# A change to a kernel

A Trainium2 kernel in Tile. Each change is traced through the code before it is run; then its result is given, and at the end why.

## The inputs

From the reference program:

~~~python
D_MODEL = 1024
BATCH = 1
SEQ = 256
DEPTH = 2
D_FF = 2752
HEAD_DIM = 64
HEAD_SLOTS = 16
NUM_BUCKETS = 32
T5_MAX_EXACT = 16
T5_MAX_DIST = 128
Q_BLOCK = 128
GATHER_Q_BLOCK = 32
RMS_EPS = 1e-6
NEG_INF = -1e30
MLA_HEADS = 8
MLA_NOPE = 64
MLA_ROPE = 32
MLA_V = 64
MLA_Q_LORA = 256
MLA_KV_LORA = 128
ROPE_THETA = 10000.0
NSA_HEADS = 8
NSA_GROUPS = 2
NSA_HPG = NSA_HEADS // NSA_GROUPS
NSA_CMP_LEN = 32
NSA_CMP_STRIDE = 16
NSA_CMP_HID = 256
NSA_SLC_BLOCK = 64
NSA_SLC_TOP = 8
NSA_WINDOW = 512
NSA_FORCED = 1e6
DIL_PAIRS = ((128, 1), (512, 4), (2048, 16))
DIL_HPG = 4
DIL_SLOTS = len(DIL_PAIRS) * DIL_HPG
MOBA_HEADS = 4
MOBA_BLOCK = 256
MOBA_TOP = 3
EV_SPLITS = (MLA_Q_LORA, MLA_KV_LORA, MLA_ROPE, NSA_HEADS * HEAD_DIM) + (NSA_GROUPS * HEAD_DIM,) * 6 + (3 * NSA_HEADS,)
EV_COLS = sum(EV_SPLITS)
EV_OUT = MLA_HEADS * MLA_V + NSA_HEADS * HEAD_DIM
OD_SPLITS = (DIL_SLOTS * HEAD_DIM,) * 3 + (MOBA_HEADS * HEAD_DIM,) * 3
OD_COLS = sum(OD_SPLITS)
def setup_inputs(seed: int = 0) -> dict:
    key = jax.random.key(seed)
    keys = iter(jax.random.split(key, 32))
    def nrm(shape, scale):
        return jax.random.normal(next(keys), shape, jnp.float32) * scale
    return {
        'x': nrm((BATCH, SEQ, D_MODEL), 1.0),
        'c': nrm((BATCH, D_MODEL), 1.0),
        't5_bias': nrm((NUM_BUCKETS, HEAD_SLOTS), 0.5),
        'ada_w': nrm((DEPTH, D_MODEL, 9 * D_MODEL), D_MODEL ** -0.5),
        'ada_b': nrm((DEPTH, 9 * D_MODEL), 0.02),
        'norm_g': 1.0 + nrm((DEPTH, 3, D_MODEL), 0.05),
        'ffn_w_in': nrm((DEPTH, 2, D_MODEL, 2 * D_FF), D_MODEL ** -0.5),
        'ffn_w_out': nrm((DEPTH, 2, D_FF, D_MODEL), D_FF ** -0.5),
        'ev_w_in': nrm((N_EVEN, D_MODEL, EV_COLS), D_MODEL ** -0.5),
        'ev_w_out': nrm((N_EVEN, EV_OUT, D_MODEL), EV_OUT ** -0.5),
        'mla_q_norm_g': 1.0 + nrm((N_EVEN, MLA_Q_LORA), 0.05),
        'mla_kv_norm_g': 1.0 + nrm((N_EVEN, MLA_KV_LORA), 0.05),
        'mla_w_uq': nrm((N_EVEN, MLA_Q_LORA, MLA_HEADS * (MLA_NOPE + MLA_ROPE)), MLA_Q_LORA ** -0.5),
        'mla_w_ukv': nrm((N_EVEN, MLA_KV_LORA, MLA_HEADS * (MLA_NOPE + MLA_V)), MLA_KV_LORA ** -0.5),
        'mla_qk_g': 1.0 + nrm((N_EVEN, 2, MLA_NOPE + MLA_ROPE), 0.05),
        'nsa_cmp_pe': nrm((N_EVEN, 2, NSA_CMP_LEN, HEAD_DIM), 0.1),
        'nsa_cmp_w1': nrm((N_EVEN, 2, NSA_CMP_LEN * HEAD_DIM, NSA_CMP_HID), (NSA_CMP_LEN * HEAD_DIM) ** -0.5),
        'nsa_cmp_w2': nrm((N_EVEN, 2, NSA_CMP_HID, HEAD_DIM), NSA_CMP_HID ** -0.5),
        'nsa_qk_g': 1.0 + nrm((N_EVEN, 2, HEAD_DIM), 0.05),
        'od_w_in': nrm((N_ODD, D_MODEL, OD_COLS), D_MODEL ** -0.5),
        'od_w_out': nrm((N_ODD, OD_OUT, D_MODEL), OD_OUT ** -0.5),
        'dil_qk_g': 1.0 + nrm((N_ODD, 2, HEAD_DIM), 0.05),
        'moba_qk_g': 1.0 + nrm((N_ODD, 2, HEAD_DIM), 0.05),
    }
def setup_inputs(seed=0):
    import zlib
    import numpy as np
    out = dict(_drawn_inputs(seed))
    spreads = {}
    factors = {'mla_q_norm_g': 8.0,
     'mla_kv_norm_g': 4.141,
     'mla_qk_g': 8.0,
     'nsa_cmp_pe': 4.83,
     'nsa_qk_g': 8.0,
     'dil_qk_g': 8.0,
     'moba_qk_g': 8.0}
    for name, (base, spread) in spreads.items():
        noise = np.random.default_rng([zlib.crc32(name.encode()), seed]).standard_normal(out[name].shape)
        drawn = base * np.exp(spread * noise) if base else spread * noise
        out[name] = jnp.asarray(drawn.astype(out[name].dtype))
    for name, factor in factors.items():
        out[name] = (out[name] * factor).astype(out[name].dtype)
    return out
~~~

## The kernel

This version passes the check below. Parts that the changes do not touch are left out, as marked.

~~~python
import math
from contextlib import ExitStack
import numpy as np
import concourse.bass as bass
import concourse.tile as tile
from concourse import mybir
from concourse._compat import with_exitstack
F32 = mybir.dt.float32
I32 = mybir.dt.int32
F32R = mybir.dt.float32r
AF = mybir.ActivationFunctionType
OP = mybir.AluOpType
AX = mybir.AxisListType
S = 256
D = 1024
DFF = 2752
EPS = 1e-6
NEG = -1e30
NS = 8
XN = 3
SLOT = 2048
HLN = 4
CP_ID, CP_MASK, CP_MC, CP_ROPE, CP_ONE, CP_FOLD, CP_SEL, CP_HM, CP_NEG, CP_W = 0, 128, 384, 416, 544, 576, 640, 768, 776, 806
NROW = 49
NCOPY = 32
R_N, R_D, R_M = 37, 41, 45
# ... lines 27 to 36 left out
):
    nc = tc.nc
    V, A, G, T = nc.vector, nc.scalar, nc.gpsimd, nc.tensor
    def AP(src, off, dims):
        return bass.AP(tensor=src.tensor, offset=src.offset + off, ap=[list(d) for d in dims])
    const = ctx.enter_context(tc.tile_pool(name="const", bufs=1))
    slots = ctx.enter_context(tc.tile_pool(name="slots", bufs=NS))
    hl = ctx.enter_context(tc.tile_pool(name="hl", bufs=HLN))
    keep = ctx.enter_context(tc.tile_pool(name="keep", bufs=1))
    small = ctx.enter_context(tc.tile_pool(name="small", bufs=4))
    psum = ctx.enter_context(tc.tile_pool(name="psum", bufs=4, space=bass.MemoryType.PSUM))
    dram = ctx.enter_context(tc.tile_pool(name="dram", bufs=1, space=bass.MemoryType.DRAM))
    ctx.enter_context(tc.manual_schedule())
    def acc():
        return psum.tile([128, 512], F32, tag="acc", name="acc")
    def wps():
        return psum.tile([128, 512], F32, tag="w", name="wps")
    jobs, tiles, done_flags = [], {}, []
# ... lines 55 to 57 left out
    def add_job(name, parts):
        index[name] = len(jobs)
        jobs.append((name, parts))
        done_flags.append(False)
    live = []
    def pump():
        while nxt[0] < len(jobs):
# ... lines 65 to 74 left out
            t = slots.tile([128, SLOT], F32, name="slot")
# ... lines 76 to 80 left out
    def take(name):
        assert name in tiles, name
        front[0] = max(front[0], index[name])
        return tiles[name]
    def done(name):
        done_flags[index[name]] = True
        tiles.pop(name)
        pump()
# ... lines 89 to 93 left out
    def add_piece(name, src, dst, rows, cols, last):
        pieces.append((name, src, dst, rows, cols, last, phase[0]))
    owed = []
    def settle():
        while owed:
            owed.pop(0)()
    def prep(later=False):
        if npre[0] >= len(pieces):
            return False
        name, src, dst, rows, cols, last, ph = pieces[npre[0]]
        if name not in tiles:
            return False
        if extra["live"] < extra["n"] and ph == extra["phase"]:
            pool = extra["pool"]
            extra["live"] += 1
        elif len(ready) - extra["live"] < HLN:
            pool = hl
        else:
            return False
        npre[0] += 1
        w = src(take(name))
        h = pool.tile([128, 1024], F32R, tag="H", name="H")
        l = pool.tile([128, 1024], F32R, tag="L", name="L")
        hv, lv = dst(h[0:rows, 0:cols]), dst(l[0:rows, 0:cols])
        A.activation(hv, w, AF.Copy)
        def rest():
            V.tensor_tensor(lv, w, hv.bitcast(F32), op=OP.subtract)
            if last:
                done(name)
        ready.append((h, l, pool))
        if later:
            owed.append(rest)
        else:
            rest()
        return True
    def piece(i):
        settle()
        while len(ready) <= i:
            if not prep():
                bg_next()
        return ready[i][0:2]
    def pop(n=1):
        for _ in range(n):
            if ready.pop(0)[2] is not hl:
                extra["live"] -= 1
        while prep():
            pass
    def mm3(o, sh, sl, wh, wl, start, stop):
        T.matmul(o, lhsT=sh, rhs=wh, start=start, stop=False)
        T.matmul(o, lhsT=sh, rhs=wl, start=False, stop=False)
        T.matmul(o, lhsT=sl, rhs=wh, start=False, stop=stop)
    def ada_job(i, s):
        for jh in range(2):
            add_job(("ada", i, s, jh), [(
                lambda t: t[:, 0:2048].rearrange("p (j c) -> p j c", j=4),
                AP(ada_w, i * D * 9 * D + jh * 4 * 9 * D + s * 512, [[8 * 9 * D, 128], [9 * D, 4], [1, 512]]))])
    WI = 2 * DFF
    ident_dst = lambda v: v
    def ab_job(f, c, kh):
        i, w = divmod(f, 2)
        base = (i * 2 + w) * D * WI
        width = 512 if c < 5 else 192
        nk = 2 if c < 5 else 4
        parts = []
        for s in range(2):
            parts.append((
                lambda t, s=s: t[:, s * nk * width:(s + 1) * nk * width].rearrange("p (k c) -> p k c", k=nk),
                AP(ffn_w_in, base + kh * nk * 128 * WI + s * DFF + c * 512,
                   [[WI, 128], [128 * WI, nk], [1, width]])))
        add_job(("ab", f, c, kh), parts)
    def o_job(f, u):
        i, w = divmod(f, 2)
        ob = (i * 2 + w) * DFF * D
        if u < 10:
            add_job(("o", f, u), [(
                lambda t: t[:, 0:2048].rearrange("p (k c) -> p k c", k=2),
                AP(ffn_w_out, ob + u * 256 * D, [[D, 128], [128 * D, 2], [1, D]]))])
        else:
            add_job(("o", f, 10), [
                (lambda t: t[:, 0:1024], AP(ffn_w_out, ob + 2560 * D, [[D, 128], [1, D]])),
                (lambda t: t[0:64, 1024:2048], AP(ffn_w_out, ob + 2688 * D, [[D, 64], [1, D]]))])
    def u_piece(f, u, kp):
        c, h = divmod(u, 2)
        n = 256 if u < 10 else 192
        width = 512 if c < 5 else 192
        nk = 2 if c < 5 else 4
        kh, kk = divmod(2 * kp, nk)
        add_piece(("ab", f, c, kh),
                  lambda t: t[:, 0:2 * nk * width].rearrange("p (s k c) -> p k s c", s=2, k=nk)
                  [:, kk:kk + 2, :, 256 * h:256 * h + n],
                  lambda v: v.rearrange("p (k s c) -> p k s c", k=2, s=2), 128, 4 * n,
                  (h == 1 or u == 10) and kk + 2 == nk)
    def o_piece(f, u, ft):
        rows = 64 if (u, ft) == (10, 1) else 128
        add_piece(("o", f, u), lambda t: t[0:rows, 1024 * ft:1024 * ft + 1024], ident_dst, rows, 1024, ft == 1)
    def ffn_stream(f, ada, first=None):
        ada = list(ada)
        n = len(ada)
        share = [0, 0] + [n * c // 4 for c in range(5)] if first else [n * c // 5 for c in range(6)] + [n]
        phase[0] = f
        for c in range(6):
            for kh in range(4 if c < 5 else 2):
                if c == 0 and kh == 2 and first:
                    first()
                ab_job(f, c, kh)
            if c:
                o_job(f, 2 * c - 1)
            o_job(f, 2 * c)
            if f == 0 and c == 2:
                add_job("bias", lambda: write_bias())
            for a in ada[share[c]:share[c + 1]]:
                ada_job(*a)
        for u in range(11):
            if u == 0 and first:
                for uu in range(2):
                    for kp in range(2):
                        u_piece(f, uu, kp)
                for uu in range(2):
                    for kp in range(2, 4):
                        u_piece(f, uu, kp)
            elif not (u == 1 and first):
                for kp in range(4):
                    u_piece(f, u, kp)
# ... lines 217 to 222 left out
    def norm_ada(n):
        i, b = divmod(n, 3)
        return [(i, 6 * b + s) for s in (0, 2, 1, 3)]
    def gate_ada(n):
        i, b = divmod(n, 3)
        return [(i, 6 * b + s) for s in (4, 5)]
# ... lines 229 to 231 left out
    plan_ada = {"f0": gate_ada(0) + norm_ada(1) + norm_ada(2)[0:2], "ev": gate_ada(1) + norm_ada(2)[2:4],
                "f1": gate_ada(2) + norm_ada(3) + norm_ada(4), "f2": gate_ada(3) + norm_ada(5),
                "od": gate_ada(4), "f3": gate_ada(5)}
    ffn_stream(0, plan_ada["f0"], first=lambda: [ada_job(*a) for a in norm_ada(0)[2:4]])
    phase[0] = -1
    EVC = (((0, 0, 416), (416, 928, 384)), ((0, 416, 512), (512, 1312, 408)))
# ... lines 238 to 268 left out
    for q in range(6):
        for kh in range(2):
            add_job(("odi", q, kh), [(
                lambda t: t[:, 0:2048].rearrange("p (k c) -> p k c", k=4),
                AP(od_w_in, kh * 512 * 3072 + (0, 1, 2, 4, 5, 3)[q] * 512, [[3072, 128], [128 * 3072, 4], [1, 512]]))])
            if q in (1, 3) and kh == 0:
                ada_job(*od_ada.pop(0))
            for k in range(2):
# ... lines 277 to 286 left out
    xs = [keep.tile([128, D], F32, name=f"x{t}") for t in range(2)]
    cact = const.tile([128, 8], F32, name="cact")
    craw = const.tile([128, 8], F32, name="craw")
    cp = const.tile([128, CP_W], F32, name="cp")
    es0 = ExitStack()
    fp0 = es0.enter_context(tc.tile_pool(name="ffn0", bufs=2))
    setup_cm = tc.tile_pool(name="setup", bufs=1)
    setup = setup_cm.__enter__()
    rows = [setup.tile([n, 128], F32, name=f"rows{r}") for r, n in enumerate((72, 72, 48, NROW))]
# ... lines 296 to 303 left out
    w2 = const.tile([128, 2, 2, 64], F32, name="w2")
    ropeg = const.tile([128, 2, 32], F32, name="ropeg")
    vec = [const.tile([128, n], F32, name=f"vec{r}") for r, n in enumerate((72, 72, 48, NROW))]
    ones = const.tile([128, 1], F32, name="ones")
    onesr = const.tile([128, 128], F32R, name="onesr")
    V.memset(ones, 1.0)
    bias_c = const.tile([128, 2, 8, 15], F32, name="bias_c")
    scr = dram.tile([24, NCOPY, 384], F32, name="scr")
    t5x = setup.tile([33, 16], F32, name="t5x")
    t5r = setup.tile([128, 16], F32, name="t5r")
    t5d = setup.tile([128, 4, 8], F32, name="t5d")
    rb = setup.tile([16, 4, 384], F32, name="rb")
    oh = setup.tile([33, 1536], F32, name="oh")
    ohw = setup.tile([128, 496], F32, name="ohw")
# ... lines 318 to 338 left out
    def vcol(r):
        return vec[3][:, r:r + 1]
# ... lines 341 to 343 left out
    def write_bias():
        for b0, k, h0, nh in ((0, 0, 8, 8), (8, 1, 0, 4), (12, 2, 4, 4), (16, 3, 8, 4), (20, 0, 12, 4)):
            nc.sync.dma_start(scr[b0:b0 + nh],
                              rb[h0:h0 + nh, k, None, :].to_broadcast([nh, NCOPY, 384]))
    pump()
    A.activation(cact, craw, AF.Silu)
    V.memset(onesr.bitcast(F32), 1.0)
    def rsqrt(r, v, n):
        t = small.tile([128, 32], F32, tag="rs", name="rs")[0:r.shape[0], 0:n]
        V.tensor_scalar(r.bitcast(I32), v.bitcast(I32), -0.5, float(0x5f3759df - 2 ** 22 - 2 ** 31), op0=OP.mult, op1=OP.add)
        for _ in range(3):
            if n == 1:
                V.scalar_tensor_tensor(t, r, v, r, op0=OP.mult, op1=OP.mult)
            else:
                V.tensor_tensor(t, r, r, op=OP.mult)
                V.tensor_tensor(t, t, v, op=OP.mult)
            V.scalar_tensor_tensor(r, t, 1.5, r, op0=OP.subtract, op1=OP.mult)
    def half_mean(v, m):
        V.tensor_scalar(v, v, 0.5 / m, 0.5 * EPS, op0=OP.mult, op1=OP.add)
    modS, modG, gates = {}, {}, {}
    def ada_steps(i, s, factor, eng):
        b, q = divmod(s, 6)
        n = 3 * i + b
        st = []
        first = n == 0 and q < 4
        def part(jh):
            w = take(("ada", i, s, jh))[:, 0:2048].rearrange("p (j c) -> p j c", j=4)
            c4 = cact[:, 4 * jh:4 * jh + 4]
            if jh == 0:
                st.extend(small.tile([128, 512], F32, tag="ada", name="ada", bufs=3) for _ in range(1))
                if q >= 4:
                    G.memset(st[0], 0.0)
                    G.dma_start(st[0][0:1, :], AP(ada_b, i * 9 * D + s * 512, [[512, 1], [1, 512]]))
            if eng is V:
                a = st[0]
                for j in range(3 if first else 4):
                    if jh == 0 and j == 0 and q < 4:
                        V.tensor_scalar(a, w[:, j], c4[:, j:j + 1], None, op0=OP.mult)
                    else:
                        V.scalar_tensor_tensor(a, w[:, j], c4[:, j:j + 1], a, op0=OP.mult, op1=OP.add)
                if first:
                    if jh == 0:
                        st.append(acc())
                    for c in range(4):
                        T.matmul(st[1][:, c:c + 1], lhsT=w[:, 3, 128 * c:128 * c + 128], rhs=c4[:, 3:4],
                                 start=jh == 0 and c == 0, stop=False, skip_group_check=True)
            else:
                G.tensor_tensor(w, w, c4[:, :, None].to_broadcast([128, 4, 512]), op=OP.mult)
                G.tensor_tensor(w[:, 0:2], w[:, 0:2], w[:, 2:4], op=OP.add)
                if jh == 0 and q < 4:
                    G.tensor_tensor(st[0], w[:, 0], w[:, 1], op=OP.add)
                else:
                    G.tensor_tensor(w[:, 0], w[:, 0], w[:, 1], op=OP.add)
                    G.tensor_tensor(st[0], st[0], w[:, 0], op=OP.add)
            done(("ada", i, s, jh))
        def finA():
            if q >= 4:
                st.extend(keep.tile([128, 512], F32R, tag="ytmp", name="ahl", bufs=2) for _ in range(2))
                A.activation(st[1], st[0], AF.Copy)
                owed.append(lambda: V.tensor_tensor(st[2], st[0], st[1].bitcast(F32), op=OP.subtract))
        def finB():
            settle()
            ps = st[1] if first else wps()
            if q >= 4:
                if q == 4:
                    gates[n] = keep.tile([128, D], F32, tag="gate", name="gate", bufs=1)
                for z in range(2):
                    T.matmul(ps, lhsT=onesr, rhs=st[1 + z], start=z == 0, stop=z == 1)
                A.activation(gates[n][:, (q - 4) * 512:(q - 3) * 512], ps, AF.Copy, scale=factor)
                return
            for c in range(4):
                T.matmul(ps[:, c:c + 1], lhsT=st[0][:, 128 * c:128 * c + 128], rhs=ones,
                         start=c == 0 and not first, stop=c == 3, skip_group_check=True)
            bcol = vec[i][:, 4 * s:4 * s + 4]
            c0 = 4 * (q % 2)
            if q < 2:
                if n not in modS:
                    modS[n] = const.tile([128, 8], F32, name=f"modS{n}")
                V.tensor_tensor(modS[n][:, c0:c0 + 4], ps[:, 0:4], bcol, op=OP.add)
            else:
                if n not in modG:
                    modG[n] = const.tile([128, 8], F32, name=f"modG{n}")
                o = modG[n][:, c0:c0 + 4]
                V.scalar_tensor_tensor(o, ps[:, 0:4], 1.0, bcol, op0=OP.add, op1=OP.add)
                V.tensor_tensor(o, o, vec[2][:, 8 * n + c0:8 * n + c0 + 4], op=OP.mult)
        return [lambda: part(0), lambda: part(1)], finA, finB
    bgq, fins, tick = [], [], [0]
    def bg_fill(lst, eng=V):
        for i, s in lst:
            n = 3 * i + s // 6
            parts, fa, fb = ada_steps(i, s, 1.0 if n % 3 == 1 else 0.5, eng)
            def last(p=parts[1], fa=fa, fb=fb):
                p()
                fins.append((tick[0] + 1, fa))
                fins.append((tick[0] + 2, fb))
            bgq.append((index["ada", i, s, 0], parts[0]))
            bgq.append((index["ada", i, s, 1], last))
    def due(force=False):
        while fins and (force or fins[0][0] <= tick[0]):
            fins.pop(0)[1]()
    def bg(n=2):
        tick[0] += 1
        due()
        lim = index[pieces[npre[0]][0]] if npre[0] < len(pieces) else len(jobs)
        while bgq and n > 0 and bgq[0][0] < lim:
            n -= 1
            bgq.pop(0)[1]()
    def bg_next():
        if len(fins) > 1:
            due(True)
        bgq.pop(0)[1]()
    def bg_flush():
        while bgq:
            bg_next()
        due(True)
    def xtile():
        return keep.tile([128, 1152], F32, tag="xn", name="xn", bufs=3)
    def norm_scale(t, v):
        r = small.tile([128, 1], F32, tag="nr", name="nr")
        rsqrt(r, v, 1)
        xn = xtile()[:, 0:D]
        V.tensor_scalar(xn, xs[t], r, None, op0=OP.mult)
        return xn
    def norm_T(n, two, y, bank):
        yH, yL = y
        yts = []
        for z, (t, q, xn) in enumerate(two):
            ps = bank()
            yt = keep.tile([128, 4, 128], F32, tag="ytmp", name="ytmp", bufs=2)
            for k in range(4):
                T.transpose(ps[:, 128 * k:128 * k + 128], xn[:, (4 * q + k) * 128:(4 * q + k + 1) * 128], ident)
            for k in range(4):
                kk = 4 * q + k
                src = ps[:, 128 * k:128 * k + 128]
                g, sh = modG[n][:, kk:kk + 1], modS[n][:, kk:kk + 1]
                if z == 0:
                    V.tensor_scalar(yt[:, k], src, g, sh, op0=OP.mult, op1=OP.add)
                else:
                    A.activation(yt[:, k], src, AF.Identity, bias=sh, scale=g)
            yts.append(yt)
        for yt, (t, q, _) in zip(yts, two):
            qs, tsl = slice(4 * q, 4 * q + 4), slice(128 * t, 128 * t + 128)
            A.activation(yH[:, qs, tsl], yt, AF.Copy)
            V.tensor_tensor(yL[:, qs, tsl], yt, yH[:, qs, tsl].bitcast(F32), op=OP.subtract)
    def new_y():
        return tuple(keep.tile([128, 8, S], F32R, tag=f"y{z}", name=f"y{z}", bufs=1) for z in range(2))
    def ybuf(z, dtype=F32):
        return keep.tile([128, 2048], dtype, tag=f"y{z}", name=f"yb{z}", bufs=1)
    def residual(t, o, gate, last):
        ss = small.tile([128, 2], F32, tag="ss", name="ss")
        v = small.tile([128, 2], F32, tag="nv", name="nv")
        for h in range(2):
            sl = slice(512 * h, 512 * h + 512)
            tmp = keep.tile([128, 512], F32, tag="ytmp", name="rtmp", bufs=2)
# ... lines 498 to 507 left out
    class Block:
        def __init__(self, o, n):
            self.o, self.n, self.last = o, n, n == 5
            self.y = None
            self.xn = [None, None]
        def res(self, t):
            v = residual(t, self.o, gates[self.n], self.last)
            if not self.last:
                self.xn[t] = norm_scale(t, v)
        def tr(self, t):
            if self.last:
                return
            if self.y is None:
                self.y = new_y()
            norm_T(self.n + 1, [(t, q, self.xn[t]) for q in range(2)], self.y, wps)
    cnt = [0]
    def evac(dst, src):
        cnt[0] += 1
        if cnt[0] % 2:
            A.activation(dst, src, AF.Copy)
        else:
            V.tensor_copy(dst, src)
    def scaled_evac(dst, src, scale):
        cnt[0] += 1
        if cnt[0] % 2:
            A.activation(dst, src, AF.Identity, scale=scale)
        else:
            V.tensor_scalar(dst, src, scale, None, op0=OP.mult)
    def split_evac(dst, src):
        A.activation(dst[0], src, AF.Copy)
        V.tensor_tensor(dst[1], src, dst[0].bitcast(F32), op=OP.subtract)
    def ffn(f, blk, ada, begin=None):
# ... lines 540 to 542 left out
        with (es0 if f == 0 else ExitStack()) as es:
            fp = fp0 if f == 0 else es.enter_context(tc.tile_pool(name=f"ffn{f}", bufs=2))
            st = {}
            def more():
                extra.update(pool=es.enter_context(tc.tile_pool(name=f"hl{f}", bufs=XN)), n=XN, phase=f)
            o = None
            def mmU(ab, t, kp, m, h, l):
                yH, yL = blk.y
                for kk in range(2):
                    k = 2 * kp + kk
                    tsl = slice(128 * t, 128 * t + 128)
                    sl = slice(kk * 2 * m, (kk + 1) * 2 * m)
                    mm3(ab[:, 0:2 * m], yH[:, k, tsl], yL[:, k, tsl], h[:, sl], l[:, sl], k == 0, k == 7)
            def silu(u, ab, m):
                g = []
                for t in range(2):
                    s = fp.tile([128, 256], F32, tag="s", name="s", bufs=2)
                    A.activation(s[:, 0:m], ab[t][:, 0:m], AF.Silu)
                    gt = fp.tile([128, 256], F32, tag="g", name="g", bufs=4)
                    V.tensor_tensor(gt[:, 0:m], s[:, 0:m], ab[t][:, m:2 * m], op=OP.mult)
                    g.append(gt)
                st[u] = g
            def TT(u, ts):
                m = 256 if u < 10 else 192
                g = st[u]
                if ts[0] == 0:
                    st[u, "T"] = fp.tile([128, 2, 2, S], F32R, tag="gT", name="gT", bufs=3)
                gT = st[u, "T"]
                ps = wps()
                for ft in range(2):
                    mm = min(128, m - 128 * ft)
# ... lines 574 to 584 left out
            def O(u, t, ft, h, l, qs=(0, 1)):
                mm = 64 if (u, ft) == (10, 1) else 128
                gT = st[u, "T"]
                tsl = slice(128 * t, 128 * t + 128)
                for q in qs:
                    sl = slice(512 * q, 512 * q + 512)
                    mm3(o[t][q], gT[0:mm, 0, ft, tsl], gT[0:mm, 1, ft, tsl], h[0:mm, sl], l[0:mm, sl],
                        u == 0 and ft == 0, u == 10 and ft == 1)
            u0 = 0
            if begin:
# ... lines 595 to 598 left out
                late_setup()
                o = [[acc(), acc()] for _ in range(2)]
                TT(0, (0, 1))
                for ft in range(2):
# ... lines 603 to 609 left out
            for u in range(u0, 11):
                m = 256 if u < 10 else 192
                ab = [wps(), wps()]
                if u == 0:
                    for kp in range(4):
                        mmU(ab[0], 0, kp, m, *piece(kp))
                    blk.tr(1)
                    for kp in range(4):
                        mmU(ab[1], 1, kp, m, *piece(0))
                        pop()
                    o = [[acc(), acc()] for _ in range(2)]
                else:
                    for kp in range(4):
# ... lines 623 to 629 left out
                bg(2)
                if begin and u == 8:
                    setup_cm.__exit__(None, None, None)
                    more()
# ... lines 634 to 658 left out
    def attention(ap, units, fill=lambda i: None):
        n = len(units)
        nbmax = max(len(u["br"]) for u in units)
        st = {}
        def s0(i):
            u = units[i]
            st[i] = []
            for qT, kT, _, _ in u["br"]:
                ps = wps()
                T.matmul(ps[:, 0:128], lhsT=qT[:, 0:128], rhs=kT[:, 0:128], start=True, stop=True)
                T.matmul(ps[:, 128:384], lhsT=qT[:, 128:256], rhs=kT[:, 0:256], start=True, stop=True)
                st[i].append(ps)
        def logits(i):
            u = units[i]
            s = xtile().rearrange("p (b c) -> p b c", b=3)
            nm = small.tile([128, 3, 2], F32, tag="nm", name="nm")
# ... lines 675 to 680 left out
            if u.get("joint", False):
                nj = small.tile([128, 2], F32, tag="nj", name="nj")
# ... lines 683 to 685 left out
        def exps(i):
            s, nm = st[i]
            den = small.tile([128, 3, 2], F32, tag="den", name="den")
            for b in range(len(units[i]["br"])):
                for q, c0, c1 in ((0, 0, 128), (1, 128, 384)):
                    A.activation(s[:, b, c0:c1], s[:, b, c0:c1], AF.Exp, scale=-1.0, bias=nm[:, b, q:q + 1],
                                 accum_out=den[:, b, q:q + 1])
            st[i] = (s, den)
        def scale(i):
# ... lines 695 to 697 left out
            rd = small.tile([128, 3, 2], F32, tag="rd", name="rd")
# ... lines 699 to 710 left out
        def turns(i):
            p, _ = st[i]
            pss = []
            for b in range(len(units[i]["br"])):
                ps = acc()
                for q in range(3):
                    T.transpose(ps[:, 128 * q:128 * q + 128], p[:, b, 128 * q:128 * q + 128], ident)
                pss.append(ps)
            st[i] = pss
        def out_of(i):
            pt = ap.tile([128, nbmax, 384], F32, tag="PT", name="PT", bufs=2)
            for b, ps in enumerate(st[i]):
                if b == 2:
                    V.tensor_copy(pt[:, b, :], ps[:, 0:384])
                else:
                    A.activation(pt[:, b, :], ps[:, 0:384], AF.Copy)
            st[i] = pt
        def s3(i):
            pair = [(units[j], st.pop(j), j % 2) for j in (i - 1, i)]
            o = acc()
            first = True
            if "extra" in units[i]:
                units[i]["extra"](o)
                first = False
            nb = len(units[i]["br"])
            for b in range(nb):
                for z in range(2):
                    for u, pt, hp in pair:
                        v = u["br"][b][3]
                        T.matmul(o[64 * hp:64 * hp + 64, 128 * z:256], lhsT=v[z], rhs=pt[:, b, 256 * z:256 + 128 * z],
                                 start=first and b == 0 and z == 0, stop=b == nb - 1 and z == 1,
                                 skip_group_check=True)
            st["o"] = (units[i]["dst"], o)
        def s4():
            if "o" in st:
                d, o = st.pop("o")
                split_evac(d() if callable(d) else d, o[:, 0:256])
# ... lines 748 to 750 left out
        for i in range(n + 2):
            last = 1 <= i <= n
            if i >= 3 and i % 2 == 1:
                s3(i - 2)
            if last:
# ... lines 756 to 769 left out
    def out_proj(oT, nj, n):
        o = [[acc(), acc()] for _ in range(2)]
        blk = Block(o, n)
        def mm(t, j, h, l, qr=(0, 1)):
            tsl = slice(128 * t, 128 * t + 128)
            sh, sl = oT(j)
            for q in qr:
                qs = slice(512 * q, 512 * q + 512)
                mm3(o[t][q], sh[:, tsl], sl[:, tsl], h[:, qs], l[:, qs], j == 0, j == nj - 1)
# ... lines 779 to 796 left out
    def load_bias(dst, b0):
        for a in range(0, 128, NCOPY):
            G.dma_start(dst[a:a + NCOPY], AP(scr, b0 * NCOPY * 384 + 127 - a,
                                             [[383, NCOPY], [NCOPY * 384, dst.shape[1]], [1, 256]]))
    def even(blk, ada):
        bg_fill(ada, G)
        with tc.tile_pool(name="ev", bufs=1) as ep:
            vn = [ep.tile([128, 2, 128], F32, name=f"vn{t}") for t in range(2)]
            vml = [ep.tile([128, 8, 64], F32, name=f"vml{t}") for t in range(2)]
            qT = ep.tile([128, 4, S], F32, name="qTn")
            kZ = ep.tile([128, 2, 2, S], F32, name="kZ")
            gt = ep.tile([128, 2, 24], F32, name="gt")
            VB = ep.tile([128, 4, 2, 64], F32, name="VB")
            PcT = ep.tile([128, S], F32, name="PcT")
            hs = ep.tile([32, 2, 256], F32, name="hs")
            hT = ep.tile([128, 2, 2, 30], F32, name="hT")
            cc = ep.tile([30, 2, 64], F32, name="cc")
            kcT = ep.tile([128, 2, 16], F32, name="kcT")
            Pc = ep.tile([128, 16, 16], F32, name="Pc")
            G.memset(kcT, 0.0)
            G.memset(Pc, 0.0)
            e1_cm = tc.tile_pool(name="ev1", bufs=1)
            e1 = e1_cm.__enter__()
            rtab = e1.tile([128, 2, 2, 2, 32], F32, name="rtab")
# ... lines 821 to 825 left out
            def rot(dst, src, nh, tab):
                t1 = e1.tile([128, 8, 32], F32, name="rot1", tag="rot1")
                t2 = e1.tile([128, 8, 32], F32, name="rot2", tag="rot2")
                G.tensor_tensor(t1[:, 0:nh], src, tab[:, None, 0, :].to_broadcast([128, nh, 32]), op=OP.mult)
                G.tensor_tensor(t2[:, 0:nh, 0:16], src[:, :, 16:32],
                                tab[:, None, 1, 0:16].to_broadcast([128, nh, 16]), op=OP.mult)
                G.tensor_tensor(t2[:, 0:nh, 16:32], src[:, :, 0:16],
                                tab[:, None, 1, 16:32].to_broadcast([128, nh, 16]), op=OP.mult)
                G.tensor_tensor(dst, t1[:, 0:nh], t2[:, 0:nh], op=OP.add)
            pa = [[acc(), acc()] for _ in range(2)]
            pb = []
            def mm(a, h, t, k, ph, pl):
                yH, yL = blk.y
                tsl = slice(128 * t, 128 * t + 128)
                for z, (d, _, n) in enumerate(EVC[h]):
                    mm3(a[t][z][:, 0:n], yH[:, k, tsl], yL[:, k, tsl], ph[:, d:d + n], pl[:, d:d + n], k == 0, k == 7)
            def proj1(k0, k1):
                for k in range(k0, k1):
                    for t in range(2):
                        mm(pb, 1, t, k, *piece(0))
                    pop()
# ... lines 847 to 852 left out
            for k in range(HLN, 8):
                for t in range(2):
                    mm(pa, 0, t, k, *piece(0))
                pop()
            pb.extend([wps(), wps()] for _ in range(2))
            proj1(0, 2)
            c32 = ((0, 256, 256), (256, 384, 128), (384, 416, 32))
            cqn = [e1.tile([128, 416], F32, name=f"cqn{t}") for t in range(2)]
            kn = [e1.tile([128, 2, 128], F32, name=f"kn{t}") for t in range(2)]
            jk = xtile()
            ss = small.tile([128, 2, 3], F32, tag="mss", name="mss")
            rr = small.tile([128, 2, 3], F32, tag="mrr", name="mrr")
# ... lines 865 to 878 left out
            krt = e1.tile([128, 2, 32], F32, name="krt")
# ... lines 880 to 882 left out
            cT = e1.tile([128, 3, S], F32, name="cT")
            for q in range(3):
                ps = acc()
                for t in range(2):
                    T.transpose(ps[:, 128 * t:128 * t + 128], cqn[t][:, 128 * q:128 * q + 128], ident)
                scaled_evac(cT[:, q, :], ps[:, 0:256], vcol(32 + q))
            T4 = keep.tile([128, 4, S], F32, tag="gate", name="T4", bufs=1)
            for t in range(2):
                ps = acc()
                for a in range(4):
                    T.transpose(ps[:, 128 * a:128 * a + 128], kcd[:, t, a].rearrange("p a c -> p (a c)"), ident)
# ... lines 894 to 899 left out
            AA = xtile()[:, 0:1024].rearrange("p (v i a) -> p v i a", v=2, i=16)
# ... lines 901 to 910 left out
            wuq = take(("uq",))[:, 0:1536].rearrange("p (k c) -> p k c", k=2)
            qps = [[acc(), acc()] for _ in range(2)]
            for t in range(2):
                for z, (c0, c1) in enumerate(((0, 480), (480, 768))):
# ... lines 915 to 919 left out
            ssq = small.tile([128, 2, 16], F32, tag="ssq", name="ssq")
            rq = small.tile([128, 2, 16], F32, tag="rq", name="rq")
# ... lines 922 to 932 left out
            for t in range(2):
                f = e1.tile([128, 8, 96], F32, name="qf", tag="qf", bufs=2)
# ... lines 935 to 944 left out
            proj1(6, 8)
            ph = acc()
            w1 = [[take(("w1", kv, z))[:, 0:2048].rearrange("p (k c) -> p k c", k=8) for z in range(2)]
                  for kv in range(2)]
# ... lines 949 to 957 left out
            ss = small.tile([128, 2, 12], F32, tag="nss", name="nss")
            rr = small.tile([128, 2, 12], F32, tag="nrr", name="nrr")
# ... lines 960 to 972 left out
            qn = e1.tile([128, 2, 4, 2, 64], F32, name="qn")
# ... lines 974 to 983 left out
            def turn(src, dst, sc, t):
                for hh in range(2):
                    ps = acc()
                    for j in range(4):
                        T.transpose(ps[0:96, 128 * j:128 * j + 128], src[:, 4 * hh + j, :], ident)
                    scaled_evac(dst[:, 4 * hh:4 * hh + 4, 128 * t:128 * t + 128],
                                ps[0:96, :].rearrange("p (h c) -> p h c", h=4), vec[3][0:96, sc:sc + 1])
            for t in range(2):
                turn(qf[t], qTm, 35, t)
            wukv = take(("ukv",))[:, 0:1024]
            kps = [[wps(), wps()] for _ in range(2)]
            for t in range(2):
                for z in range(2):
# ... lines 997 to 1010 left out
            for t in range(2):
                tsl = slice(128 * t, 128 * t + 128)
                ps = acc()
                for p in range(4):
                    T.transpose(ps[:, 128 * p:128 * p + 128], qn[:, t, p].rearrange("q g c -> q (g c)"), ident)
                scaled_evac(qT[:, :, tsl], ps.rearrange("p (a c) -> p a c", a=4), gq["n"])
                ps = acc()
                for b in range(2):
                    T.transpose(ps[:, 128 * b:128 * b + 128], kn[t][:, b], ident)
                for g in range(2):
                    scaled_evac(kZ[:, :, g, tsl], ps[:, 0:256].rearrange("p (a c) -> p a c", a=2), gk["n"][g])
            for t in range(2):
                kf = e1.tile([128, 8, 96], F32, name="qf", tag="qf", bufs=2)
# ... lines 1024 to 1027 left out
                turn(kf, kTm, 36, t)
            pz = wps()
            for kv in range(2):
                T.matmul(pz[0:32, 256 * kv:256 * kv + 256],
# ... lines 1032 to 1038 left out
            with tc.tile_pool(name="ev2", bufs=1) as e2:
                oT = e2.tile([128, 4, 2, S], F32R, name="oT")
                ba = e2.tile([128, 8, 256], F32, name="ba")
                kcn = e2.tile([30, 2, 64], F32, name="kcn")
                Sc = e2.tile([128, 16, 15], F32, name="Sc")
                vrep = e2.tile([128, 64], F32, name="vrep")
                cm = e2.tile([128, 16], F32, name="cm")
                cd = e2.tile([128, 16], F32, name="cd")
                sk = e2.tile([30, 1], F32, name="sk")
                rk = e2.tile([30, 1], F32, name="rk")
# ... lines 1049 to 1053 left out
                def c0():
                    ps = hold["p"] = acc()
                    for kv in range(2):
                        for k in range(2):
                            c = 64 * kv + 32 * k
                            T.transpose(ps[:, c:c + 32], hs[:, kv, 128 * k:128 * k + 128], ident[0:32, 0:32])
                def c1():
                    V.tensor_copy(hT, hold["p"][:, 0:128].rearrange("p (v k c) -> p v k c", v=2, k=2)[:, :, :, 0:30])
                    pc = hold["p"] = acc()
                    for kv in range(2):
                        for k in range(2):
                            T.matmul(pc[0:30, 64 * kv:64 * kv + 64], lhsT=hT[:, kv, k, :], rhs=w2[:, kv, k, :],
                                     start=k == 0, stop=k == 1)
                def c2():
                    V.tensor_copy(cc, hold["p"][0:30, 0:128].rearrange("p (v c) -> p v c", v=2))
                    A.activation(kcn[:, 0], cc[:, 0], AF.Square, accum_out=sk)
                    ps = hold["p"] = acc()
                    T.matmul(ps[:, 0:64], lhsT=cp[0:30, CP_SEL:CP_SEL + 128], rhs=cc[:, 1], start=True, stop=True)
                def c3():
                    half_mean(sk, 64)
                    rsqrt(rk, sk, 1)
                    V.tensor_scalar(kcn, cc[:, 0:1, :].to_broadcast([30, 2, 64]), rk, None, op0=OP.mult)
                    A.activation(vrep, hold["p"][:, 0:64], AF.Copy)
                    ps = hold["p"] = acc()
                    T.transpose(ps[:, 0:30], kcn.rearrange("p a c -> p (a c)"), ident[0:30, 0:30])
                def c4():
                    for g in range(2):
                        gs = slice(64 * g, 64 * g + 64)
                        V.tensor_scalar(kcT[gs, g, 0:15], hold["p"][gs, 15 * g:15 * g + 15], gkn[gs], None, op0=OP.mult)
                    ps = hold["p"] = acc()
                    psv = ps[:, 0:256].rearrange("q (t h n) -> q t h n", t=2, h=8)
                    for t in range(2):
                        for p in range(4):
                            T.matmul(psv[:, t, 2 * p:2 * p + 2, :], lhsT=qT[:, p, 128 * t:128 * t + 128], rhs=kcT,
                                     start=True, stop=True)
                def c5():
                    psv = hold["p"][:, 0:256].rearrange("q (a n) -> q a n", n=16)
                    V.tensor_tensor(Sc, psv[:, :, 0:15], bias_c.rearrange("q t h n -> q (t h) n"), op=OP.add)
                    V.tensor_reduce(cm, Sc, axis=AX.X, op=OP.max)
                    V.tensor_tensor(Sc, Sc, cm[:, :, None].to_broadcast([128, 16, 15]), op=OP.subtract)
                    A.activation(Sc, Sc, AF.Exp)
                def c6():
                    V.tensor_tensor(VB.rearrange("p a g c -> p (a g) c"), vrep[:, None, :].to_broadcast([128, 8, 64]),
                                    cp[:, CP_HM:CP_HM + 8, None].to_broadcast([128, 8, 64]), op=OP.mult)
                    S4 = Sc.rearrange("q (t h) n -> q t h n", t=2)
                    V.tensor_tensor(S4, S4, mc01[:, :, None, :].to_broadcast([128, 2, 8, 15]), op=OP.mult)
                    V.tensor_reduce(cd, Sc, axis=AX.X, op=OP.add)
                    V.tensor_scalar(cd, cd, 1e-30, None, op0=OP.max)
                    V.reciprocal(cd, cd)
                def c7():
                    c4d = cd.rearrange("q (t p g) -> q t p g", t=2, g=2)
                    V.tensor_tensor(c4d, c4d, gt.rearrange("q t (g p b) -> q t p g b", g=2, p=4)[:, :, :, :, 0], op=OP.mult)
                    V.tensor_tensor(Pc[:, :, 0:15], Sc, cd[:, :, None].to_broadcast([128, 16, 15]), op=OP.mult)
                    ps = hold["p"] = acc()
                    for t in range(2):
                        T.transpose(ps[:, 128 * t:128 * t + 128],
                                    Pc[:, 8 * t:8 * t + 8, :].rearrange("q h n -> q (h n)"), ident)
                def c8():
                    V.tensor_copy(PcT, hold["p"][:, 0:256])
                chain = [c0, c1, c2, c3, c4, c5, c6, c7, c8]
                late = (9, 10, 12, 13, 14, 15, 16, 17)
                def fill(i):
                    if 1 <= i <= 9:
                        chain[i - 1]()
                    if i in late:
                        fins.pop(0)[1]()
                    if i >= 13:
                        prep(True)
                gv = gt.rearrange("q t (h b) -> q h b t", b=3)
                o2 = []
                def dst2(p):
                    if not o2:
                        o2.append(ybuf(1, F32R).rearrange("p (j z c) -> p j z c", j=4, z=2))
                    return o2[0][:, p, 0, :], o2[0][:, p, 1, :]
                def mk2(p, g):
                    h = 4 * g + p
                    def extra_(o_):
                        T.matmul(o_[:, 0:256], lhsT=VB[:, p].rearrange("p g c -> p (g c)"), rhs=PcT, start=True,
                                 stop=False, skip_group_check=True)
                    return dict(br=[(qT[:, p, :], kZ[:, b, g, :], ba[:, h, :],
                                     [vn[t][:, b, 64 * g:64 * g + 64] for t in range(2)]) for b in range(2)],
                                extra=extra_, gate=gv[:, h, 1:3, :], dst=lambda: dst2(p))
# ... lines 1136 to 1141 left out
    def odd(blk, ada):
        bg_fill(ada, G)
        with tc.tile_pool(name="od", bufs=1) as op_:
            oT = op_.tile([128, 4, 2, S], F32R, name="oTo")
            vt = [op_.tile([128, 16, 64], F32, name=f"vt{t}") for t in range(2)]
            qT = op_.tile([128, 8, S], F32, name="qTo")
            kZ = op_.tile([128, 8, 2, S], F32, name="kZo")
# ... lines 1149 to 1152 left out
            def proj(c):
                a = [acc(), acc()]
                def mm(t, kp, h, l):
                    yH, yL = blk.y
                    tsl = slice(128 * t, 128 * t + 128)
                    for kk in range(2):
                        k = 2 * kp + kk
                        mm3(a[t], yH[:, k, tsl], yL[:, k, tsl], h[:, 512 * kk:512 * kk + 512],
                            l[:, 512 * kk:512 * kk + 512], k == 0, k == 7)
# ... lines 1162 to 1175 left out
                for c0, c1, kind, h0 in plan[c]:
# ... lines 1177 to 1182 left out
                    ss = small.tile([128, 16], F32, tag="oss", name="oss")
                    rr = small.tile([128, 16], F32, tag="orr", name="orr")
# ... lines 1185 to 1194 left out
            def trans(c):
                for qn, m, h0, kind in nat.pop(c, []):
                    for t in range(2):
                        ps = wps()
                        for j in range(m // 2):
                            T.transpose(ps[:, 128 * j:128 * j + 128],
# ... lines 1201 to 1213 left out
            with tc.tile_pool(name="od2", bufs=1) as o2:
# ... lines 1215 to 1218 left out
                def br(h):
                    return (qT[:, h // 2, :], kZ[:, h // 2, h % 2, :], ba[h // 8][:, h % 8, :], [vt[t][:, h, :] for t in range(2)])
# ... lines 1221 to 1226 left out
    def transpose_rows(r):
        n = rows[r].shape[0]
        ps = acc()
        T.transpose(ps[:, 0:n], rows[r], ident[0:n, 0:n])
        A.activation(vec[r], ps[:, 0:n], AF.Copy)
    def late_setup():
# ... lines 1233 to 1237 left out
        for k in range(4):
            ps = acc()
            T.matmul(ps[0:16, 0:384], lhsT=t5x, rhs=oh[:, 384 * k:384 * k + 384], start=True, stop=True)
            A.activation(rb[:, k, :], ps[0:16, 0:384], AF.Copy)
        for i in range(4):
            sl = slice(32 * i, 32 * i + 32)
            A.activation(t5d[sl, i].rearrange("b (p g) -> b p g", g=2),
                         t5r[sl, 8:16].rearrange("b (g p) -> b p g", g=2), AF.Copy)
        ps = acc()
        psv = ps[:, 0:256].rearrange("q (t n h) -> q t n h", t=2, n=16)
        for t in range(2):
# ... lines 1249 to 1253 left out
                        .to_broadcast([128, 2, 15, 8]), op=OP.add)
    def startup(mmU):
        ab = [[wps(), wps()] for _ in range(2)]
        bg_fill(norm_ada(0))
        parts = [p for _, p in bgq]
        bgq.clear()
        ss = small.tile([128, 4], F32, tag="ss0", name="ss0", bufs=1)
        v = small.tile([128, 2], F32, tag="nv", name="nv")
        r = small.tile([128, 2], F32, tag="nr0", name="nr0", bufs=1)
        for t in range(2):
            for h in range(2):
                tmp = keep.tile([128, 512], F32, tag="ytmp", name="rtmp", bufs=2)
                A.activation(tmp, xs[t][:, 512 * h:512 * h + 512], AF.Square, accum_out=ss[:, 2 * h + t:2 * h + t + 1])
        for z in (0, 2):
            transpose_rows(z)
        V.tensor_tensor(v, ss[:, 0:2], ss[:, 2:4], op=OP.add)
        half_mean(v, D)
        rsqrt(r, v, 2)
        xn = [xtile()[:, 0:D] for _ in range(2)]
        for t in range(2):
            A.activation(xn[t], xs[t], AF.Copy, scale=r[:, t:t + 1])
        for p in parts[0:4]:
            p()
        for q in range(2):
            due(True)
            norm_T(0, [(t, q, xn[t]) for t in range(2)], blk0.y, acc)
            if q == 0:
                piece(3)
                for p in parts[4:]:
                    p()
            for uu in range(2):
                for kp in range(2):
                    for t in range(2):
                        mmU(ab[uu][t], t, 2 * q + kp, 256, *piece(0))
                    pop()
        return ab
    blk0 = Block(None, -1)
    blk0.y = new_y()
    blk = ffn(0, blk0, plan_ada["f0"], begin=startup)
    blk = even(blk, plan_ada["ev"])
    blk = ffn(1, blk, plan_ada["f1"])
    blk = ffn(2, blk, plan_ada["f2"])
    blk = odd(blk, plan_ada["od"])
    ffn(3, blk, plan_ada["f3"])
def _bucket(dist):
    n = np.maximum(dist, 0)
    nf = np.maximum(n, 1).astype(np.float32)
    large = 16 + (np.log(nf / np.float32(16)) / np.float32(math.log(8.0)) * np.float32(16)).astype(np.int32)
    return np.where(n < 16, n, np.minimum(large, 31))
def _constants():
# ... lines 1304 to 1314 left out
    cp[:, CP_FOLD:CP_FOLD + 64] = np.kron(np.eye(2), np.tile(np.eye(32), (2, 1)))
# ... lines 1316 to 1332 left out
_INS = ['x', 'c', 't5_bias', 'ada_w', 'ada_b', 'norm_g', 'ffn_w_in', 'ffn_w_out', 'ev_w_in', 'ev_w_out',
        'mla_q_norm_g', 'mla_kv_norm_g', 'mla_w_uq', 'mla_w_ukv', 'mla_qk_g', 'nsa_cmp_pe', 'nsa_cmp_w1',
        'nsa_cmp_w2', 'nsa_qk_g', 'od_w_in', 'od_w_out', 'dil_qk_g', 'moba_qk_g']
_OUTS = [((1, 256, 1024), 'float32')]
def kernel(**inputs):
# ... lines 1338 to 1345 left out
    for name, a in every:
        a = _np.ascontiguousarray(a)
        arrays[f"in_{name}_dram"] = a
        args.append(nc.dram_tensor(f"in_{name}_dram", a.shape, _mybir.dt.from_np(a.dtype), kind="ExternalInput").ap())
    for i, (shape, dtype) in enumerate(_OUTS):
        dt = _mybir.dt.from_np(_np.dtype(dtype))
        args.append(nc.dram_tensor(f"out_{i}_dram", shape, dt, kind="ExternalOutput").ap())
# ... lines 1353 to 1357 left out
~~~

## The check

Each version is built for the chip and then run in the instruction-level simulator with its race detector on. The run must end, and the outputs must be finite and agree with the reference within bounds. A version can fail by a data race, a semaphore race, a deadlock, NaN or inf, wrong values, a read of memory that it has not written, or a refusal by the build. The simulator fills memory that was never written with NaN and refuses most reads of bytes that still belong to an earlier tile. Tile gives a tile its slot at its first write; tiles of one tag take their slots in the order in which the code first writes them, while other ready work may be reordered; a deadlock over slots is found when the kernel is built.

## Change 1, to the kernel above

~~~diff
--- before.py
+++ after.py
@@ -365,7 +365,7 @@
         b, q = divmod(s, 6)
         n = 3 * i + b
         st = []
-        first = n == 0 and q < 4
+        first = n == 0 and q in (0, 2)
         def part(jh):
             w = take(("ada", i, s, jh))[:, 0:2048].rearrange("p (j c) -> p j c", j=4)
             c4 = cact[:, 4 * jh:4 * jh + 4]
@@ -403,7 +403,7 @@
                 owed.append(lambda: V.tensor_tensor(st[2], st[0], st[1].bitcast(F32), op=OP.subtract))
         def finB():
             settle()
-            ps = st[1] if first else wps()
+            ps = st[1] if first else (acc if n == 0 and q < 4 else wps)()
             if q >= 4:
                 if q == 4:
                     gates[n] = keep.tile([128, D], F32, tag="gate", name="gate", bufs=1)
@@ -1274,6 +1274,7 @@
             A.activation(xn[t], xs[t], AF.Copy, scale=r[:, t:t + 1])
         for p in parts[0:4]:
             p()
+        prep()
         for q in range(2):
             due(True)
             norm_T(0, [(t, q, xn[t]) for t in range(2)], blk0.y, acc)
~~~

### Trace

1. The hunks.
 - `first = n == 0 and q in (0, 2)`: selects which startup modulation jobs split work between VectorE and TensorE. It touches `st[1]` (PSUM tag "acc"), `st[0]` (tag "ada"), and the `range(3 if first else 4)` loop.
 - `ps = st[1] if first else (acc if n == 0 and q < 4 else wps)()`: gives jobs q=1 and q=3 of n=0 a PSUM tile at `finB`, tag "acc" rather than "w".
 - `prep()` after `parts[0:4]`: one early H/L split into pool `hl` on ACT and VectorE.

2. Which jobs change? `norm_ada(0)` gives s = 0, 2, 1, 3, so n=0 and q=s. `parts[0:4]` are the two halves of q=0 and q=2, still `first`. `parts[4:]` are q=1 and q=3, now not `first`.

3. Arithmetic of q=1. At jh=0, `range(4)` runs j=0 as `V.tensor_scalar(a, w[:, j], ...)`, which writes all of `a`, then j=1,2,3 accumulate. At jh=1, j=0 takes the second branch (jh is not 0) and adds, up to j=3. That is 8 terms per column. The old form put j=3 of each half on TensorE through `w[:, 3, ...]` against `c4[:,3:4]`; those two terms are now in `a`. None is lost or doubled, because `if first:` skips the matmuls.

4. Does `finB` read a missing entry? For q=1, `st` has one element and `st[1]` is evaluated only when `first`. `finA` does nothing for q<4. The matmuls read `st[0]`, written in step 3, and `ones`, set by `V.memset(ones, 1.0)`.

5. Accumulate flags. For q=1, c=0 has `start=c == 0 and not first`, which is True, and c=1..3 have False. The Trainium skill's PSUM page says a start clears the bits of the whole bank over the quadrants written, and a later matmul overwrites where the bit is clear. M is 128, so all four quadrants are cleared; columns 1..3 overwrite stale data. For q=0 and q=2, the first start is still the jh=0, c=0 matmul, and `finB` passes False, adding onto columns 0..3. Both are right.

6. PSUM slots: can "acc" with 4 buffers stall? First writes in order: `transpose_rows(0)`, `transpose_rows(2)`, q=0 `st[1]`, q=2 `st[1]`, two from `norm_T` at q=0, then q=1 `ps`, q=3 `ps`, then two from `norm_T` at q=1.
 - The fifth and sixth wait on the two ACT evacuations in `transpose_rows`, emitted earlier.
 - The seventh and eighth wait on the `finB` reads of q=0 and q=2, in the first `due(True)`, also earlier.
 - The ninth and tenth wait on the first `norm_T`'s reads.
 Every wait points backward. Using `wps()` instead would have met the four `ab` banks held until the last `mmU`; the second hunk avoids that.

7. Are `modS[0]` and `modG[0]` halves written before being read? c0 = 4*(q%2): q=0,2 fill columns 0..3 before the first `norm_T`, q=1,3 fill 4..7 in the second `due(True)`, before `norm_T` reads kk=4..7. `vec[0]` and `vec[2]` come from `transpose_rows` earlier. Each VectorE op has one PSUM input.

8. The early `prep()`. Its first piece is `("ab", 0, 0, 0)`; if absent from `tiles` it returns False harmlessly. Otherwise `ready` is empty, so the pool is `hl` unless `extra` is live, and `more()` for phase 0 comes only at u == 8. ACT writes H, VectorE writes L from `w` and H. u=0 has h=0, so `last` is False and `done` is not called; no slot is freed early.

9. Does the later count hold? `piece(3)` loops while `len(ready) <= 3`. It starts from one and preps three more: (u0,kp1), (u1,kp0), (u1,kp1). The total is 4 = HLN, so it never reaches `bg_next` on the emptied `bgq`. Order of pieces and of `done` calls is unchanged. `pump` is partly left out, but no `done` falls between the early `take` and `piece(3)`, so `front` is the same when `pump` next runs.

10. Could the earlier ACT instruction block the load it needs? `name in tiles` means `pump` had already emitted that load. Any slot it reuses is freed by `parts[0:4]`, whose VectorE and TensorE work is ahead and whose ACT input `cact` is written before startup. VectorE's subtract waits on that ACT copy, itself behind only `xn`, which needs the earlier `rsqrt`. No cycle forms.

11. Slot lifetime for q=1: w[:, 3] is now read by VectorE before `done`, so the reuse waits on that tracked reader. Tag "ada" is written as before: four tiles over three buffers, the fourth waiting on q=0's `finB` matmuls, already emitted.

12. Weighing: no fault found. The riskiest new access is the "acc" tile taken in `finB` for q=1 and q=3; it closes on the first `due(True)`, whose reads free the needed slots. The forecast is a pass.

Verdict before the run: it passes the check (chance of passing: 94 in 100).

### Result

The version passed the check.

## Why change 1 passed

A near version deadlocked:

~~~text
DeadlockException: Deadlock detected!
Tile acc_1338 (needed by I-1340, InstMatmult from kernel.py::411) is waiting for a slot of tag 'acc' (without tag= or offset=, a tile's tag is its name) of pool 'psum' (bufs=4); all of that tag's slots are held by acc_557, acc_558, acc_559, acc_560.
Tile slot_1483 (needed by I-1484, InstDMACopy from kernel.py::77) is waiting for a slot of tag 'slot' (without tag= or offset=, a tile's tag is its name) of pool 'slots' (bufs=8); all of that tag's slots are held by slot_1207, slot_1209, slot_1228, slot_1247, slot_1250, slot_1295, slot_1351, slot_1357.
[cut]
~~~

From that version to this one:

~~~diff
--- before.py
+++ after.py
@@ -404,5 +404,5 @@
         def finB():
             settle()
-            ps = st[1] if first else (acc if n == 0 else wps)()
+            ps = st[1] if first else (acc if n == 0 and q < 4 else wps)()
             if q >= 4:
                 if q == 4:
~~~

The easiest place to break is the second choice in `finB`, which serves both the startup modulation jobs and the gate jobs. `gate_ada(0)` yields `(0, 4)` and `(0, 5)`, and both have n = 0. In the near version `(acc if n == 0 else wps)()` therefore gave them tag "acc" as well.

They run in the background during `ffn` 0, after the tiles of `o = [[acc(), acc()] for _ in range(2)]` have taken all four "acc" slots by their first writes. O keeps accumulating into these up to `u == 10 and ft == 1`. `Block(o, n)` pairs the sums with `gates[self.n]`, so the gate matmul waits for banks that are freed only after later work.

The message agrees: `acc_1338`, needed by a matmul, waits on `acc_557` to `acc_560`. By the diff's line numbers, line 411 is the gate's `onesr` matmul in `finB`; the four consecutive numbers fit the four `o` tiles. The waiting `slot_1483` looks like a follow-on, since staging slots stop being freed.

`and q < 4` sends the gate jobs back to "w". Through this choice only q = 1 and q = 3 take "acc", inside `startup`, before `o` exists. The deciding rule, `bufs=4` per tag, comes from the code and the message.

On a chip. No chip run of this version is shown, and a pass in the simulator leaves that open.

The trace in hindsight. The forecast was right. Step 6 decided it: four "acc" slots suffice in startup, and `wps()` would have met the four held `ab` banks; its ten first writes recount correctly. It never asked what `q < 4` excludes, namely the gate jobs, which the near run shows deadlocking.

Step 10 is false in "itself behind only `xn`": ACT also has the four Square activations and the two `transpose_rows` copies ahead. All are emitted earlier, so its conclusion stands. Step 6 is loose in "held until the last `mmU`": `startup` returns `ab` unread, so those banks stay held past it, which only strengthens its point. Steps 9 and 10 lean on `pump`, partly left out. The result settles the doubt about the early `prep()`.

To carry over. When an edit moves a PSUM tile to another tag by a condition, list every job that meets the condition, including those run later, and check which long-lived accumulators then hold all of that tag's slots.
